# A change to a kernel

A Trainium2 kernel in Tile. Each change is traced through the code before it is run; then its result is given, and at the end why.

## The inputs

From the reference program:

~~~python
D_MODEL = 1024
BATCH = 1
SEQ = 1024
DEPTH = 1
ATTN_WIDTH = D_MODEL // 2
SSM_WIDTH = D_MODEL - ATTN_WIDTH
HEAD_DIM = 64
N_Q_HEADS = ATTN_WIDTH // HEAD_DIM
N_KV_HEADS = 2
Q_PER_KV = N_Q_HEADS // N_KV_HEADS
KV_WIDTH = N_KV_HEADS * HEAD_DIM
WINDOW = 128
BLOCK = 128
SSM_GROUP = 16
N_SSM_GROUPS = SSM_WIDTH // SSM_GROUP
STATE = 64
D_FF = 4 * D_MODEL
IN_WIDTH = ATTN_WIDTH + 2 * KV_WIDTH + SSM_WIDTH
N_MOD = 6
EPS = 1e-6
NEG_INF = -1e30
DT_MIN = 1e-3
DT_MAX = 1e-1
kernel_name = "hymba_swa_s5_sqrelu_adaln"
_drawn_inputs = setup_inputs
def setup_inputs(seed: int = 0) -> dict:
    key = jax.random.key(seed)
    ks = jax.random.split(key, 32)
    f32 = jnp.float32
    def nrm(k, shape, scale):
        return jax.random.normal(k, shape, f32) * scale
    def gain(k, shape):
        return 1.0 + 0.05 * jax.random.normal(k, shape, f32)
    L, G, P, C = DEPTH, N_SSM_GROUPS, STATE, SSM_GROUP
    n_idx = jnp.arange(P, dtype=f32)[None, None, :]
    return {
        "x": nrm(ks[0], (BATCH, SEQ, D_MODEL), 1.0),
        "c": nrm(ks[1], (BATCH, D_MODEL), 1.0),
        "w_ada": nrm(ks[2], (L, D_MODEL, N_MOD * D_MODEL), 0.5 * D_MODEL ** -0.5),
        "b_ada": nrm(ks[3], (L, N_MOD * D_MODEL), 0.02),
        "pre_mix_g": gain(ks[4], (L, D_MODEL)),
        "w_in": nrm(ks[5], (L, D_MODEL, IN_WIDTH), D_MODEL ** -0.5),
        "attn_sinks": nrm(ks[6], (L, N_Q_HEADS), 0.5),
        "lam_re": -0.5 * jnp.exp(0.05 * jax.random.normal(ks[7], (L, G, P), f32)),
        "lam_im": math.pi * n_idx + 0.01 * jax.random.normal(ks[8], (L, G, P), f32),
        "log_dt": jax.random.uniform(ks[9], (L, G), f32, math.log(DT_MIN), math.log(DT_MAX)),
        "b_re": nrm(ks[10], (L, G, P, C), (2.0 * C) ** -0.5),
        "b_im": nrm(ks[11], (L, G, P, C), (2.0 * C) ** -0.5),
        "c_re": nrm(ks[12], (L, G, C, P), (2.0 * P) ** -0.5 * 4.0),
        "c_im": nrm(ks[13], (L, G, C, P), (2.0 * P) ** -0.5 * 4.0),
        "d_skip": nrm(ks[14], (L, SSM_WIDTH), 1.0),
        "w_glu": nrm(ks[15], (L, SSM_WIDTH, SSM_WIDTH), SSM_WIDTH ** -0.5),
        "b_glu": nrm(ks[16], (L, SSM_WIDTH), 0.02),
        "attn_out_g": gain(ks[17], (L, ATTN_WIDTH)),
        "ssm_out_g": gain(ks[18], (L, SSM_WIDTH)),
        "w_out": nrm(ks[19], (L, D_MODEL, D_MODEL), D_MODEL ** -0.5),
        "post_mix_g": gain(ks[20], (L, D_MODEL)),
        "pre_mlp_g": gain(ks[21], (L, D_MODEL)),
        "w_mlp_in": nrm(ks[22], (L, D_MODEL, D_FF), D_MODEL ** -0.5),
        "w_mlp_out": nrm(ks[23], (L, D_FF, D_MODEL), D_FF ** -0.5),
        "post_mlp_g": gain(ks[24], (L, D_MODEL)),
    }
def setup_inputs(seed=0):
    import zlib
    import numpy as np
    out = dict(_drawn_inputs(seed))
    spreads = {}
    factors = {'pre_mix_g': 3.466,
     'attn_sinks': 3.321,
     'lam_re': 8.0,
     'b_glu': 8.0,
     'attn_out_g': 5.806,
     'ssm_out_g': 5.423,
     'post_mix_g': 3.548,
     'pre_mlp_g': 3.499,
     'post_mlp_g': 4.282}
    for name, (base, spread) in spreads.items():
        noise = np.random.default_rng([zlib.crc32(name.encode()), seed]).standard_normal(out[name].shape)
        drawn = base * np.exp(spread * noise) if base else spread * noise
        out[name] = __import__('jax').numpy.asarray(drawn.astype(out[name].dtype))
    for name, factor in factors.items():
        out[name] = (out[name] * factor).astype(out[name].dtype)
    return out
~~~

## The kernel

This version passes the check below. Parts that the changes do not touch are left out, as marked.

~~~python
import math
from contextlib import ExitStack
import concourse.bass as bass
import concourse.tile as tile
from concourse import mybir
from concourse._compat import with_exitstack
from concourse.masks import make_identity
F32 = mybir.dt.float32
F32R = mybir.dt.float32r
BF16 = mybir.dt.bfloat16
AF = mybir.ActivationFunctionType
ALU = mybir.AluOpType
AX = mybir.AxisListType
P = 128
D = 1024
S = 1024
NT = 8
KC = 8
FF = 4096
NF = FF // P
G = 32
CI = 16
NST = 64
W = 512
EPS = 1e-6
BIG = 1e31
SLOPES = [2.0 ** (-(h + 1)) for h in range(8)]
@with_exitstack
def tile_hymba(ctx: ExitStack, tc: tile.TileContext, x, c, w_ada, b_ada, pre_mix_g, w_in,
               attn_sinks, lam_re, lam_im, log_dt, b_re, b_im, c_re, c_im, d_skip, w_glu,
               b_glu, attn_out_g, ssm_out_g, w_out, post_mix_g, pre_mlp_g, w_mlp_in,
               w_mlp_out, post_mlp_g, out, dbg=None):
    nc = tc.nc
    V, A, PL, T, SY = nc.vector, nc.scalar, nc.gpsimd, nc.tensor, nc.sync
    x = x[0].rearrange("(c j) d -> j c d", j=NT)
    out = out[0].rearrange("(c j) d -> j c d", j=NT)
    w_ada, w_in, w_glu, w_out = w_ada[0], w_in[0], w_glu[0], w_out[0]
    w1, w2 = w_mlp_in[0], w_mlp_out[0]
    cp = ctx.enter_context(tc.tile_pool(name="const", bufs=1))
    sp = ctx.enter_context(tc.tile_pool(name="slots", bufs=1))
    pp = ctx.enter_context(tc.tile_pool(name="psum", bufs=1, space=bass.MemoryType.PSUM))
    dp = ctx.enter_context(tc.tile_pool(name="dram", bufs=1, space=bass.MemoryType.DRAM))
    cnt = [0]
    def nm(s):
        cnt[0] += 1
        return f"{s}_{cnt[0]}"
    def ct(shape, dt, name):
        return cp.tile(shape, dt, tag=name, name=nm(name))
    def slot(tag, shape, dt, name):
        return sp.tile(shape, dt, tag=tag, name=nm(name))
    NBANK = {"A": 4, "B": 2, "C": 1, "D": 1}
    def ps(tag, name="ps"):
        return pp.tile([P, 512], F32, tag=tag, name=nm(name), bufs=NBANK[tag])
    rot = [0]
    def psR(tags, name="pr"):
        rot[0] += 1
        return ps(tags[rot[0] % len(tags)], name)
    def mark(name):
        if dbg is not None and "_marks" in dbg:
            dbg["_marks"].append((name, nc.cur_bb.bb.instructions[-1].name))
    def bc(ap, axis, n):
        a = ap.unsqueeze(axis)
        sh = list(a.shape)
        sh[axis] = n
        return a.broadcast_to(sh)
    def f32(ap):
        return ap.bitcast(F32)
    def mm3(ps, lh, ll, rh, rl, first, last):
        T.matmul(ps, lh, rh, start=first, stop=False)
        T.matmul(ps, lh, rl, start=False, stop=False)
        T.matmul(ps, ll, rh, start=False, stop=last)
    def tt(e, o, a, b, op):
        e.tensor_tensor(o, a, b, op=op)
    MUL, ADD, SUB = ALU.mult, ALU.add, ALU.subtract
    vrow = slot("G2S", [P, P], F32, "vrow")
    SY.dma_start(vrow[0:8], c.rearrange("o (r f) -> (o r) f", f=P))
    ident = ct([P, P], F32, "ident")
    make_identity(nc, ident)
    prm = slot("S7", [G, 16, NST], F32, "prm")
    lam = prm[:, 0:2]
    ldt = ct([G, 1], F32, "ldt")
# ... lines 82 to 86 left out
    def small_loads():
        vrow = S5[:, 3840:3968]
        A.dma_start(vrow[0:8], pre_mlp_g.rearrange("o (r f) -> (o r) f", f=P))
        A.dma_start(vrow[8:12], b_glu.rearrange("o (r f) -> (o r) f", f=P))
        for kv in range(2):
            A.dma_start(vrow[12:16, kv * 64:kv * 64 + 64],
                        attn_out_g[0].rearrange("(k i d) -> k i d", k=2, i=4)[kv])
        A.dma_start(vrow[16:20], ssm_out_g.rearrange("o (r f) -> (o r) f", f=P))
        A.dma_start(dsk, d_skip[0].rearrange("(g c) -> g c", c=CI))
        A.dma_start(snk, attn_sinks[0].partition_broadcast(P))
    xn = [slot(f"B{8 + h}", [P, 4, D], F32, "xn") for h in range(2)]
    w_ada_k = w_ada.rearrange("(q p) (s k f) -> p q s k f", p=P, s=6, f=P)
    wur = slot("S4", [P, 2, 512], F32, "wur")
    ad = {}
    def pin(ins):
        tc.keep_in_program_order(ins)
    def load_x(j):
        pin(SY.dma_start(xn[j // 4][:, j % 4, :], x[j]))
    def load_k(k):
        ad[k] = []
        for q in range(2):
            a = slot((("S0", "S1"), ("S2", "S3"), ("S6", "G2S"))[k % 3][q], [P, 4, 2, P], F32, "ad")
            for s in range(2):
                pin(SY.dma_start(a[:, :, s, :], w_ada_k[:, 4 * q:4 * q + 4, s, k, :]))
            ad[k].append(a)
    def load_wu(k):
        pin(SY.dma_start(wur[:, k % 2], w_in[k * P:(k + 1) * P, 768:1280]))
    for j in range(4):
        load_x(j)
    pin(SY.dma_start(vrow[64:112], b_ada.rearrange("o (r f) -> (o r) f", f=P)))
    pin(SY.dma_start(vrow[112:120], pre_mix_g.rearrange("o (r f) -> (o r) f", f=P)))
    load_k(0)
    for k in range(2):
        load_wu(k)
    ones = ct([P, P], F32, "ones")
    V.memset(ones, 1.0)
    sgn = ct([P, 2], F32, "sgn")
    V.memset(sgn[0:64, 0:1], 1.0)
    V.memset(sgn[64:128, 0:1], -1.0)
    V.memset(sgn[0:64, 1:2], -1.0)
    V.memset(sgn[64:128, 1:2], 1.0)
    nhalf = ct([P, 16], F32, "nhalf")
    V.memset(nhalf, -0.5)
    junk = ct([P, D], BF16, "junk")
    vt = ct([P, 84], F32, "vt")
    cT, bT = vt[:, 0:8], vt[:, 8:56]
    g_mix, g_mlp, bglu, g_att, g_ssm = vt[:, 56:64], vt[:, 64:72], vt[:, 72:76], vt[:, 76:80], vt[:, 80:84]
    vps = ps("D")
    T.transpose(vps[:, 0:8], vrow[0:8], ident[0:8, 0:8])
    V.tensor_copy(cT, vps[:, 0:8])
    cact = ct([P, KC], F32, "cact")
    A.activation(cact, cT, AF.Tanh, scale=0.5)
    V.tensor_scalar(cact, cact, 0.5, 0.5, op0=MUL, op1=ADD)
    tt(V, cact, cact, cT, MUL)
    vps = ps("C", "vps")
    T.transpose(vps[:, 0:56], vrow[64:120], ident[64:120, 64:120])
    V.tensor_copy(vt[:, 8:64], vps[:, 0:56])
    bsc = ct([P, 2, KC], F32, "bsc")
    V.tensor_scalar(bsc[:, 0], bT[:, 8:16], 1.0, None, op0=ADD)
    V.tensor_scalar(bsc[:, 1], bT[:, 32:40], 1.0, None, op0=ADD)
    def rsqrt(o, i):
        PL.tensor_scalar(o, i, EPS, None, op0=ADD)
        tt(PL, o, o, nhalf[:, 0:1], ALU.pow)
    mark("SSM parameters")
    pb = prm[:, 2:8]
    dtc = ct([G, 2], F32, "dtc")
    hpi = ct([G, 1], F32, "hpi")
    def params0():
        V.memset(pb[:, 0], math.e)
        tt(PL, dtc[:, 0:1], pb[:, 0, 0:1], ldt, ALU.pow)
        V.tensor_scalar(dtc[:, 1:2], dtc[:, 0:1], 0.5, None, op0=MUL)
        A.activation(pb[:, 1], lam[:, 0], AF.Tanh, scale=dtc[:, 1:2])
        V.tensor_scalar(pb[:, 2], pb[:, 1], -1.0, 1.0, op0=MUL, op1=ADD)
        V.reciprocal(pb[:, 2], pb[:, 2])
        V.scalar_tensor_tensor(pb[:, 2], pb[:, 1], 1.0, pb[:, 2], op0=ADD, op1=MUL)
        V.tensor_scalar(pb[:, 3], lam[:, 1], dtc[:, 0:1], None, op0=MUL)
        MAGIC = 12582912.0
        C1, C2 = 6.28125, 0.0019350051879882812
        C3 = 2 * math.pi - C1 - C2
        V.tensor_scalar(pb[:, 4], pb[:, 3], 1.0 / (2 * math.pi), MAGIC, op0=MUL, op1=ADD)
        V.tensor_scalar(pb[:, 4], pb[:, 4], MAGIC, None, op0=SUB)
        for cc in (C1, C2, C3):
            V.scalar_tensor_tensor(pb[:, 3], pb[:, 4], -cc, pb[:, 3], op0=MUL, op1=ADD)
# ... lines 170 to 172 left out
        A.activation(pb[:, 5], pb[:, 3], AF.Sin)
        A.activation(pb[:, 4], pb[:, 4], AF.Sin, scale=-1.0, bias=hpi)
    par = ct([P, 4, G], F32, "par")
    fr, fi = par[:, 2], par[:, 3]
    def params1():
        pk = prm[:, 8:16].rearrange("p (o h) n -> p o h n", o=4)
# ... lines 179 to 184 left out
        tt(PL, q0, q0, q1, ADD)
        V.tensor_scalar(q2, ar_, -1.0, None, op0=ADD)
        tt(PL, pk[:, 2, 0], q2, lr, MUL)
        tt(PL, q1, ai_, li, MUL)
        tt(PL, pk[:, 2, 0], pk[:, 2, 0], q1, ADD)
        tt(PL, pk[:, 3, 0], ai_, lr, MUL)
        tt(PL, q1, q2, li, MUL)
        tt(PL, pk[:, 3, 0], pk[:, 3, 0], q1, SUB)
        V.reciprocal(q1, q0)
        for o in (2, 3):
            tt(PL, pk[:, o, 0], pk[:, o, 0], q1, MUL)
        V.tensor_copy(pk[:, :, 1], pk[:, :, 0])
        pps = ps("C", "pps")
        for o in range(4):
            T.transpose(pps[:, o * G:(o + 1) * G], pk[:, o].rearrange("p a b -> p (a b)"), ident[0:G, 0:G])
        V.tensor_copy(par, pps[:, 0:4 * G].rearrange("p (o g) -> p o g", o=4))
    mark("pre-mix norm")
    ms = ct([P, NT], F32, "ms")
    rr = ct([P, NT], F32, "rr")
    def norm_x(j):
        t = xn[j // 4][:, j % 4, :]
        A.activation(junk, t, AF.Square, scale=1.0 / 32.0, accum_out=ms[:, j:j + 1])
        rsqrt(rr[:, j:j + 1], ms[:, j:j + 1])
        if j != 2:
            V.tensor_scalar(t, t, rr[:, j:j + 1], None, op0=MUL)
        else:
            A.activation(t, t, AF.Copy, scale=rr[:, j:j + 1])
    def w_split(k):
        wr = wur[:, k % 2]
        A.activation(wuh[:, k, :], wr, AF.Copy)
        tt(PL, wul[:, k, :], wr, f32(wuh[:, k, :]), SUB)
    wuh = slot("B4", [P, KC, 512], F32R, "wuh")
    wul = slot("B5", [P, KC, 512], F32R, "wul")
    for j in range(4):
        norm_x(j)
        if j == 2:
            w_split(0)
    mark("SSM parameters 2")
    S5 = slot("B7", [P, 4096], F32, "s5")
    braw = S5[:, 0:1024].rearrange("p (v g c) -> p v g c", v=2, g=G)
    craw = S5[:, 1024:1536].rearrange("p (q n) -> p q n", q=4)
    def c_loads():
        for h in range(2):
            src = (c_re, c_im)[h][0]
            pin(SY.dma_start(craw[:, :, 64 * h:64 * h + 64], src.rearrange("(q g) c n -> (g c) q n", q=4)))
    bb = S5[:, 2048:3072].rearrange("p (v g c) -> p v g c", v=2, g=G)
    pw = ct([P, 2, 8, G], F32, "pw")
    tw = S5[:, 3584:3840].rearrange("p (s g) -> p s g", s=8)
    def cpow(w, n, E_):
        m = 1
        while m < n:
            a_r, a_i = bc(w[:, 0, m - 1], 1, m), bc(w[:, 1, m - 1], 1, m)
            b_r, b_i = w[:, 0, 0:m], w[:, 1, 0:m]
            o_r, o_i = w[:, 0, m:2 * m], w[:, 1, m:2 * m]
            t = tw[:, 0:m]
            tt(E_, o_r, b_r, a_r, MUL)
            tt(E_, t, b_i, a_i, MUL)
            tt(E_, o_r, o_r, t, SUB)
            tt(E_, o_i, b_r, a_i, MUL)
            tt(E_, t, b_i, a_r, MUL)
            tt(E_, o_i, o_i, t, ADD)
            m *= 2
    def b_loads():
        for h in range(2):
            src = (b_re, b_im)[h][0]
            pin(SY.dma_start(braw[64 * h:64 * h + 64, 0], src.rearrange("g p c -> p g c")))
    def params2():
        A.activation(braw[0:64, 1], braw[64:128, 0], AF.Copy, scale=-1.0)
        A.activation(braw[64:128, 1], braw[0:64, 0], AF.Copy)
        tb = S5[:, 3072:3584].rearrange("p (g c) -> p g c", g=G)
        frb, fib = bc(fr, 2, CI), bc(fi, 2, CI)
        tt(PL, bb[:, 0], braw[:, 0], frb, MUL)
        tt(PL, tb, braw[:, 1], fib, MUL)
        tt(PL, bb[:, 0], bb[:, 0], tb, ADD)
        tt(PL, bb[:, 1], braw[:, 1], frb, MUL)
        tt(PL, tb, braw[:, 0], fib, MUL)
        tt(PL, bb[:, 1], bb[:, 1], tb, SUB)
        V.tensor_copy(pw[:, :, 0], par[:, 0:2])
        cpow(pw, 8, PL)
    def vecs2():
        small_loads()
        vps = ps("C", "vps")
        T.transpose(vps[:, 0:20], S5[0:20, 3840:3968], ident[0:20, 0:20])
        V.tensor_copy(vt[:, 64:84], vps[:, 0:20])
        V.tensor_scalar(bgl, bglu, 0.5, None, op0=MUL)
        V.tensor_scalar(nsk, snk, -1.0, None, op0=MUL)
    bgl = ct([P, 4], F32, "bgl")
    nsk = ct([P, 8], F32, "nsk")
    Ft = slot("B6", [P, G, P], F32, "F")
    def f_group(qg):
        gs = slice(4 * qg, 4 * qg + 4)
        eq = S5[:, 3072:3584].rearrange("p (g s c) -> p g s c", g=4, s=8)
        e2 = S5[:, 3584:4096].rearrange("p (g s c) -> p g s c", g=4, s=8)
        shp = [P, 4, 8, CI]
        pwr = pw[:, 0, :, gs].rearrange("p s g -> p g s").unsqueeze(3).broadcast_to(shp)
        pwi = pw[:, 1, :, gs].rearrange("p s g -> p g s").unsqueeze(3).broadcast_to(shp)
        tt(PL, eq, bc(bb[:, 0, gs], 2, 8), pwr, MUL)
        tt(PL, e2, bc(bb[:, 1, gs], 2, 8), pwi, MUL)
        tt(V, eq, eq, e2, ADD)
        fps = ps("C", "fps")
        for g in range(4):
            T.transpose(fps[:, g * P:(g + 1) * P], eq[:, g].rearrange("p s c -> p (s c)"), ident)
        A.activation(Ft[:, gs].rearrange("p g n -> p (g n)"), fps, AF.Copy)
    mark("startup")
    G1 = ct([P, KC], F32, "G1")
    sh1 = ct([P, KC], F32, "sh1")
    hh = [slot(f"B{0 + h}", [P, KC, 512], F32R, "h1h") for h in range(2)]
    hl = [slot(f"B{2 + h}", [P, KC, 512], F32R, "h1l") for h in range(2)]
    acc1 = slot("G1S", [P, 2, 2, 2 * P], F32, "acc1")
    hf = slot("S5", [P, 2, 512], F32, "hf")
    ups = {}
    def u_step(j, k):
        if k == 0:
            ups[j] = ps("A", "u")
        h, o = j // 4, (j % 4) * P
        mm3(ups[j], hh[h][:, k, o:o + P], hl[h][:, k, o:o + P], wuh[:, k, :], wul[:, k, :],
            k == 0, k == KC - 1)
    def h_step(k, h):
        tp = ps("B", "xt")
        for jj in range(4):
            T.transpose(tp[:, jj * P:(jj + 1) * P], xn[h][:, jj, k * P:(k + 1) * P], ident)
        full = hf[:, k % 2]
        A.activation(full, tp, AF.Identity, scale=G1[:, k:k + 1], bias=sh1[:, k:k + 1])
        A.activation(hh[h][:, k, :], full, AF.Copy)
        tt(V, hl[h][:, k, :], full, f32(hh[h][:, k, :]), SUB)
    load_k(1)
    load_k(2)
    for k in range(KC):
# ... lines 313 to 320 left out
        if k == 7:
            for j in range(4, 8):
                load_x(j)
            c_loads()
        aps = ps("D", "aps")
        accs = [acc1[:, k % 2, q] for q in range(2)]
        for i in range(4):
            for q in range(2):
                src = ad[k][q][:, i].rearrange("p s f -> p (s f)")
                sc = cact[:, 4 * q + i:4 * q + i + 1]
                if i == 0:
                    A.activation(accs[q], src, AF.Copy, scale=sc)
                else:
                    V.scalar_tensor_tensor(accs[q], src, sc, accs[q], op0=MUL, op1=ADD)
        if k:
            tt(V, accs[0], accs[0], accs[1], ADD)
        for s in range(2):
            for q in range(1 if k else 2):
                T.matmul(aps[:, s:s + 1], accs[q][:, s * P:(s + 1) * P], ones[:, 0:1],
                         start=(q == 0), stop=(q == 1 or k > 0))
        V.tensor_scalar(sh1[:, k:k + 1], aps[:, 0:1], bT[:, k:k + 1], None, op0=ADD)
        V.scalar_tensor_tensor(G1[:, k:k + 1], aps[:, 1:2], bsc[:, 0, k:k + 1], g_mix[:, k:k + 1],
                               op0=ADD, op1=MUL)
# ... lines 344 to 357 left out
    def ada_acc(s, tag, raws, ld):
        acc = slot(tag, [P, D], F32, "macc")
        for q in range(KC):
            ab = slot(raws[q % len(raws)], [P, D], F32, "adm")
            ld(SY.dma_start(ab, w_ada_m[q, s]))
            if q == 0:
                V.tensor_scalar(acc, ab, cact[:, 0:1], None, op0=MUL)
            else:
                V.scalar_tensor_tensor(acc, ab, cact[:, q:q + 1], acc, op0=MUL, op1=ADD)
            yield acc
    G2 = ct([P, KC], F32, "G2")
    sh2 = ct([P, KC], F32, "sh2")
    RAWS = ("S3", "S6", "S7", "G2S")
    def mods2():
        for s in (3, 4):
            for acc in ada_acc(s, "G1S", RAWS, pin):
                yield
            mp = ps("D", "mp")
            for k in range(KC):
                T.matmul(mp[:, k:k + 1], acc[:, k * P:(k + 1) * P], ones[:, 0:1], start=True, stop=True)
            if s == 3:
                tt(V, sh2, mp[:, 0:KC], bT[:, 24:32], ADD)
            else:
                tt(V, G2, mp[:, 0:KC], bsc[:, 1], ADD)
                tt(V, G2, G2, g_mlp, MUL)
            yield
    def gate(s, tag, gain, raws, tmp_tag, ld):
        for acc in ada_acc(s, tag, raws, ld):
            yield
        brow = slot(tmp_tag, [1, D], F32, "brow")
        ld(SY.dma_start(brow, b_ada[:, s * D:(s + 1) * D]))
        tt(V, acc[0:1], acc[0:1], brow, ADD)
        gb = slot(tmp_tag, [P, D], F32, "gb")
        ld(SY.dma_start(gb, gain[0].partition_broadcast(P)))
        for h in range(2):
            gp = ps("D", "gp")
            sl = slice(h * 512, h * 512 + 512)
            T.matmul(gp, ones, acc[:, sl], start=True, stop=True)
            tt(V, gb[:, sl], gp, gb[:, sl], MUL)
        V.tensor_copy(acc, gb)
        gates[s] = acc
    gates = {}
    def background():
        yield from mods2()
        yield from gate(2, "G1S", post_mix_g, RAWS, "S3", pin)
    bg = background()
    def bg_steps(n):
        for _ in range(n):
            next(bg, None)
# ... lines 407 to 421 left out
    U = slot("B9", [P, G, P], F32, "U")
# ... lines 423 to 446 left out
    H = st[:, 512:768].rearrange("p (C g) -> p C g", g=G)
# ... lines 448 to 460 left out
    u1, u2 = st[:, 0:G], st[:, G:2 * G]
# ... lines 462 to 480 left out
        tg = S5[:, 3072:3968].rearrange("p (g s c) -> p g s c", g=8, s=7)
# ... lines 482 to 508 left out
    A.activation(Tt, bc(ident, 1, G), AF.Copy, scale=0.0)
# ... lines 510 to 514 left out
    for qg in range(8):
        p_ = qg % 3 == 0
        E_ = PL if p_ else V
# ... lines 518 to 535 left out
        wr = slot("S0", [P, KC, P], F32, "wr")
        whi = slot("S1", [P, KC, P], F32R, "whi")
        wlo = slot("S2", [P, KC, P], F32R, "wlo")
# ... lines 539 to 548 left out
        pq = [ps("A", "pq") for _ in range(2)]
# ... lines 550 to 579 left out
    AB = slot("B0", [P, 4, 1024], F32, "AB")
    SB = AB[:, 0:2].rearrange("p a (u i k) -> p (a u) i k", u=2, i=4)
    Vd = AB[:, 2].rearrange("p (n d) -> p n d", n=8)
    PB = slot("B1", [P, 4, 1024], F32, "PB")
# ... lines 584 to 587 left out
    before = AB[:, 3, 640:768]
# ... lines 589 to 599 left out
    V.tensor_scalar(dtab, rf, rc, None, op0=ADD)
    V.tensor_scalar(tmp, dtab, 0.0, None, op0=ALU.is_lt)
    V.scalar_tensor_tensor(tmp, dtab, 128.0, tmp, op0=ALU.is_ge, op1=ADD)
# ... lines 603 to 605 left out
        tp = ps("B", "vt")
# ... lines 607 to 613 left out
    def unit_heads(t, u):
        return t.rearrange("p (v t i) -> p t v i", v=2, t=2)[:, u % 2]
    def scores(u, hook=None):
# ... lines 617 to 621 left out
        sps = [ps("A", "sc") for _ in range(2)]
        sc = [sps[e // 2][:, 256 * (e % 2) + 128 * k0:256 * (e % 2) + 256] for e in range(4)]
        prev = None
        for i in range(2):
            for t in range(2):
                for kv in range(2):
# ... lines 628 to 634 left out
                    if prev is not None:
                        tc.add_manual_dep(ins.ins, prev.ins.name,
# ... lines 637 to 666 left out
    def probs_t(u):
        Sb = SB[:, u % 4]
        tp = ps("B", "pt")
        for i in range(4):
            T.transpose(tp[:, i * P:(i + 1) * P], Sb[:, i], ident)
        A.activation(PB[:, u % 3, 0:512], tp, AF.Copy)
        if u >= 2:
            e_ = u // 2 >= 8
            src = PB[:, u % 3, 0:512] if e_ else tp
            tt(PL if e_ else V, PB[:, u % 3, 512:1024].rearrange("p (i q) -> p i q", i=4),
               src.rearrange("p (i q) -> p i q", i=4), bc(before, 1, 4), MUL)
    def values(n):
        op = ps("A", "pv")
        for u in (2 * n, 2 * n + 1):
            PT = PB[:, u % 3]
# ... lines 682 to 703 left out
    def glu_w(m):
        wr = wgr[:, m % 2]
        wg = slot("S1", [P, 2, 4, P], F32R, "wg")
        whi, wlo = wg[:, 0], wg[:, 1]
        SY.dma_start(wr, w_glu_m[:, :, m, :])
        A.activation(whi, wr, AF.Copy)
        tt(V, wlo, wr, f32(whi), SUB)
        glw[m] = (whi, wlo)
    def glu(m, h):
        whi, wlo = glw[m]
        gp = ps("D", "gl")
        sl = slice(h * 512, h * 512 + 512)
        for k in range(4):
            mm3(gp, whi[:, k, :], wlo[:, k, :], zh[:, k, sl], zl[:, k, sl], k == 0, k == 3)
        sg = sgb[:, h]
        A.activation(sg, gp, AF.Tanh, scale=0.5, bias=bgl[:, m:m + 1])
        V.tensor_scalar(sg, sg, 0.5, 0.5, op0=MUL, op1=ADD)
        zs = zsb[:, h]
        tt(PL, zs, f32(zh[:, m, sl]), f32(zl[:, m, sl]), ADD)
        tt(PL, sg, sg, zs, MUL)
        A.activation(hd[1][h][:, 0, m], sg, AF.Copy)
        tt(V, hd[1][h][:, 1, m], sg, f32(hd[1][h][:, 0, m]), SUB)
        if m == 0:
            tt(PL, sss[:, sl], sg, sg, MUL)
        else:
            tt(PL, sg, sg, sg, MUL)
            tt(PL, sss[:, sl], sss[:, sl], sg, ADD)
    ra = ct([P, 16], F32, "ra")
    def rms(v, ss):
        rp = ps("D", "rp")
        o = ra[:, 8 * v:8 * v + 8]
        for j in range(NT):
            T.matmul(rp[:, j:j + 1], ss[:, j * P:(j + 1) * P], ones[:, 0:1], start=True, stop=True)
        V.tensor_scalar(o, rp[:, 0:8], 1.0 / W, EPS, op0=MUL, op1=ADD)
        tt(PL, o, o, nhalf[:, 0:8], ALU.pow)
    woh, wol, wor = {}, {}, {}
    def wout_load(v, i):
        wr = wor[v, i] = slot(("S0", "S3", "S1", "S2")[i], [P, D], F32, "wor")
        if v == 0:
            for kv in range(2):
                r0 = (kv * 4 + i) * 64
                SY.dma_start(wr[64 * kv:64 * kv + 64, :], w_out[r0:r0 + 64, :])
        else:
            SY.dma_start(wr, w_out[W + i * P:W + (i + 1) * P, :])
    def wout_hi(v, i):
        A.activation(woh[v][:, i, :], wor[v, i], AF.Copy, scale=(g_att, g_ssm)[v][:, i:i + 1])
    def wout_lo(v, i):
        if (v, i) in [(1, 1), (1, 3)]:
            PL.tensor_scalar(wor[v, i], wor[v, i], (g_att, g_ssm)[v][:, i:i + 1], None, op0=MUL)
            return PL.tensor_tensor(wol[v][:, i, :], wor[v, i], f32(woh[v][:, i, :]), op=SUB)
        return V.scalar_tensor_tensor(wol[v][:, i, :], wor[v, i], (g_att, g_ssm)[v][:, i:i + 1],
                                      f32(woh[v][:, i, :]), op0=MUL, op1=SUB)
    def wol0():
        wol[0] = slot("B5", [P, 4, D], F32R, "wol")
        for i in range(4):
            pin(wout_lo(0, i))
# ... lines 760 to 763 left out
    for n in range(8):
# ... lines 765 to 769 left out
        for u in (2 * n, 2 * n + 1):
            if u + 3 < 16:
                scores(u + 3, wol0 if u + 3 == 15 else None)
            probs_t(u)
        values(n)
# ... lines 775 to 777 left out
        if n == 4:
            rms(1, sss)
            woh[1] = slot("B8", [P, 4, D], F32R, "woh")
            wol[1] = slot("B7", [P, 4, D], F32R, "wol")
            woh[0] = slot("B6", [P, 4, D], F32R, "woh")
            for i in range(4):
                wout_load(1, i)
# ... lines 785 to 789 left out
    mark("output projection")
    h2h = [slot(("B0", "B2")[h], [P, KC, 512], F32R, "h2h") for h in range(2)]
    h2l = [slot(("B1", "B9")[h], [P, KC, 512], F32R, "h2l") for h in range(2)]
    xs = dp.tile([NT, P, D], F32, name="xs")
    m1s = ct([P, 4, NT], F32, "m1s")
    def h2_part(j, mx_):
        h, o = j // 4, (j % 4) * P
        full = slot("S3", [P, KC, P], F32, "h2f")
        for q in range(2):
            tp = psR("BC", "x2t")
            ks = slice(4 * q, 4 * q + 4)
            for i in range(4):
                k = 4 * q + i
                T.transpose(tp[:, i * P:(i + 1) * P], mx_[:, k * P:(k + 1) * P], ident)
            for i in range(4):
                k = 4 * q + i
                A.activation(full[:, k], tp[:, i * P:(i + 1) * P], AF.Identity, scale=G2[:, k:k + 1],
                             bias=sh2[:, k:k + 1])
            V.tensor_copy(h2h[h][:, ks, o:o + P], full[:, ks])
            tt(V, h2l[h][:, ks, o:o + P], full[:, ks], f32(h2h[h][:, ks, o:o + P]), SUB)
    mx = {}
    def po_half(j, v):
        h, o = j // 4, (j % 4) * P
        if v == 1:
            mx[j] = slot(("S6", "S7", "S1")[j % 3], [P, D], F32, "mix")
        for nh in range(2):
            sl = slice(nh * 512, nh * 512 + 512)
            p_ = ps("A", "po")
            for i in range(4):
                T.matmul(p_, hd[v][h][:, 0, i, o:o + P], woh[v][:, i, sl], start=i == 0, stop=False)
                T.matmul(p_, hd[v][h][:, 1, i, o:o + P], woh[v][:, i, sl], start=False, stop=False)
            for i in range(4):
                T.matmul(p_, hd[v][h][:, 0, i, o:o + P], wol[v][:, i, sl], start=False, stop=i == 3)
            if v == 1:
                A.activation(mx[j][:, sl], p_, AF.Copy, scale=ra[:, 8 + j:9 + j])
            else:
                V.scalar_tensor_tensor(mx[j][:, sl], p_, ra[:, j:j + 1], mx[j][:, sl], op0=MUL, op1=ADD)
    po_half(0, 1)
    po_half(1, 1)
    mark("rms, wout")
    rms(0, ssa)
    def rsqrt2(o, i0, i1):
        PL.tensor_scalar(o, i0, i1, EPS, op0=ADD, op1=ADD)
        tt(PL, o, o, nhalf[:, 0:1], ALU.pow)
    def residual(j):
        jc = slice(j, j + 1)
        xin = slot("S4", [P, D], F32, "xin")
        SY.dma_start(xin, x[j])
        mx_ = mx[j]
        if j < NT - 1:
            A.activation(junk, mx_, AF.Square, scale=1.0 / 32.0, accum_out=m1s[:, 0, jc])
            tt(PL, mx_, mx_, g1p, MUL)
            rsqrt(m1s[:, 1, jc], m1s[:, 0, jc])
            V.scalar_tensor_tensor(xin, mx_, m1s[:, 1, jc], xin, op0=MUL, op1=ADD)
            SY.dma_start(xs[j], xin)
            A.activation(junk, xin, AF.Square, scale=1.0 / 32.0, accum_out=m1s[:, 2, jc])
            rsqrt(m1s[:, 3, jc], m1s[:, 2, jc])
            V.tensor_scalar(mx_, xin, m1s[:, 3, jc], None, op0=MUL)
            return
        hv = [slice(0, 512), slice(512, 1024)]
        mg = slot("B8", [P, 4, D], F32, "mg")[:, 0]
        for e, sl in enumerate(hv):
            A.activation(junk[:, sl], mx_[:, sl], AF.Square, scale=1.0 / 32.0, accum_out=mls[:, e:e + 1])
            tt(V, mg[:, sl], mx_[:, sl], g1p[:, sl], MUL)
        rsqrt2(m1s[:, 1, jc], mls[:, 0:1], mls[:, 1:2])
        for e, sl in enumerate(hv):
            V.scalar_tensor_tensor(xin[:, sl], mg[:, sl], m1s[:, 1, jc], xin[:, sl], op0=MUL, op1=ADD)
            A.activation(junk[:, sl], xin[:, sl], AF.Square, scale=1.0 / 32.0, accum_out=mls[:, 2 + e:3 + e])
        SY.dma_start(xs[j], xin)
        rsqrt2(m1s[:, 3, jc], mls[:, 2:3], mls[:, 3:4])
        for sl in hv:
            V.tensor_scalar(mx_[:, sl], xin[:, sl], m1s[:, 3, jc], None, op0=MUL)
    mls = ct([P, 4], F32, "mls")
    for j in range(NT):
        if j >= 2:
            po_half(j, 1)
        po_half(j, 0)
        if j:
            h2_part(j - 1, mx[j - 1])
        residual(j)
    h2_part(NT - 1, mx[NT - 1])
    mark("MLP")
    acc = [slot(("B3", "B4")[h], [P, 4, D], F32, "facc") for h in range(2)]
    fr_ = slot("B8", [P, 4, S], F32, "ftmp")
    w1c = w1.rearrange("(k p) (c f) -> c p k f", p=P, f=P)
    w2c = w2.rearrange("(c p) d -> c p d", p=P)
    w1t = {}
    f2s = {}
    def mlp_w(ci):
        b = ci % 2
        wr = slot("S0", [P, KC, P], F32, "w1r")
        SY.dma_start(wr, w1c[ci])
        whi = slot(("S1", "S5")[b], [P, KC, P], F32R, "w1h")
        wlo = slot("S2" if b == 0 else ("G2S" if ci == 1 else "S4"), [P, KC, P], F32R, "w1l")
        A.activation(whi, wr, AF.Copy)
        tt(V, wlo, wr, f32(whi), SUB)
        w1t[ci] = (whi, wlo)
        t = f2s[ci] = slot("B0" if ci == NF - 1 else ("B7", "B6", "B5")[ci % 3], [P, 4, S], F32R, "f2w2")
        wr2 = slot("S3", [P, D], F32, "w2r")
        SY.dma_start(wr2, w2c[ci])
        A.activation(t[:, 2], wr2, AF.Copy)
        tt(V, t[:, 3], wr2, f32(t[:, 2]), SUB)
    def mlp_in(ci, h):
        b = ci % 2
        whi, wlo = w1t[ci]
        t = f2s[ci]
        sl = slice(h * 512, h * 512 + 512)
        p_ = ps("A", "fi")
        for k in range(KC):
            mm3(p_, whi[:, k, :], wlo[:, k, :], h2h[h][:, k, :], h2l[h][:, k, :], k == 0, k == KC - 1)
        r_, s_ = fr_[:, b, sl], fr_[:, 2 + b, sl]
        A.activation(r_, p_, AF.Relu)
        tt(PL, s_, r_, r_, MUL)
        A.activation(t[:, 0, sl], r_, AF.Square)
        tt(V, t[:, 1, sl], s_, f32(t[:, 0, sl]), SUB)
    m2s = ct([P, 4, NT], F32, "m2s")
    def mlp_out(cs, last):
        for j in range(NT):
            o = j * P
            cols = [slice(0, 512), slice(512, 1024)]
            if last:
                xin = slot(("S0", "S4", "S6", "S7")[j % 4], [P, D], F32, "xo")
                SY.dma_start(xin, xs[j])
                if j == NT - 1:
                    cols = [slice(0, 512), slice(512, 768), slice(768, 1024)]
            for e_, sl in enumerate(cols):
                p_ = psR("BBCD", "fo")[:, 0:sl.stop - sl.start]
                for e, ci in enumerate(cs):
                    t = f2s[ci]
                    mm3(p_, t[:, 0, o:o + P], t[:, 1, o:o + P], t[:, 2, sl], t[:, 3, sl], e == 0, e == len(cs) - 1)
                a = acc[j // 4][:, j % 4, sl]
                if cs[0] == 0:
                    A.activation(a, p_, AF.Copy)
                else:
                    tt(V, a, a, p_, ADD)
                if last:
                    A.activation(junk[:, sl], a, AF.Square, scale=1.0 / 32.0, accum_out=m2s[:, e_, j:j + 1])
                    ag = fr_[:, j % 4, sl]
                    tt(V if j == NT - 1 else PL, ag, a, g2p[:, sl], MUL)
            if last:
                r_ = m2s[:, 3, j:j + 1]
                if j == NT - 1:
                    tt(PL, m2s[:, 0, j:j + 1], m2s[:, 0, j:j + 1], m2s[:, 1, j:j + 1], ADD)
                rsqrt2(r_, m2s[:, 0, j:j + 1], m2s[:, len(cols) - 1, j:j + 1])
                for sl in cols[::-1]:
                    V.scalar_tensor_tensor(xin[:, sl], fr_[:, j % 4, sl], r_, xin[:, sl], op0=MUL, op1=ADD)
                    SY.dma_start(out[j][:, sl], xin[:, sl])
    mlp_w(0)
    mlp_w(1)
    for h in range(2):
        for ci in range(2):
            mlp_in(ci, h)
    for b in range(NF // 2 - 2):
        mlp_w(2 * b + 2)
        mlp_in(2 * b + 2, 0)
        mlp_in(2 * b + 2, 1)
        if b == 1:
            for _ in gate(5, "G2S", post_mlp_g, ("S6",), "S7", lambda i: i):
                pass
            g2p = gates[5]
        mlp_out([2 * b, 2 * b + 1], False)
        mlp_w(2 * b + 3)
        mlp_in(2 * b + 3, 0)
        mlp_in(2 * b + 3, 1)
    for ci in (NF - 2, NF - 1):
        mlp_w(ci)
        mlp_in(ci, 0)
        mlp_in(ci, 1)
    mlp_out([NF - 4, NF - 3, NF - 2, NF - 1], True)
_INS = ['x', 'c', 'w_ada', 'b_ada', 'pre_mix_g', 'w_in', 'attn_sinks', 'lam_re', 'lam_im', 'log_dt',
        'b_re', 'b_im', 'c_re', 'c_im', 'd_skip', 'w_glu', 'b_glu', 'attn_out_g', 'ssm_out_g', 'w_out',
        'post_mix_g', 'pre_mlp_g', 'w_mlp_in', 'w_mlp_out', 'post_mlp_g']
_OUTS = [((1, 1024, 1024), 'float32')]
def kernel(**inputs):
    import numpy as _np
    import concourse.bacc as _bacc
    import concourse.tile as _tile
    from concourse import mybir as _mybir
    from concourse.bass_utils import run_bass_kernel_spmd as _run
    nc = _bacc.Bacc("TRN2", target_bir_lowering=False, num_devices=1)
    arrays, args = {}, []
    for name in _INS:
        a = _np.ascontiguousarray(inputs[name])
        arrays[f"in_{name}_dram"] = a
        args.append(nc.dram_tensor(f"in_{name}_dram", a.shape, _mybir.dt.from_np(a.dtype), kind="ExternalInput").ap())
    for i, (shape, dtype) in enumerate(_OUTS):
        dt = _mybir.dt.from_np(_np.dtype(dtype))
        args.append(nc.dram_tensor(f"out_{i}_dram", shape, dt, kind="ExternalOutput").ap())
    with _tile.TileContext(nc, schedule_with_timeline_sim=True) as tc:
        tile_hymba(tc, *args)
    r = _run(nc, [arrays], core_ids=[0])
    got = tuple(r.results[0][f"out_{i}_dram"] for i in range(len(_OUTS)))
    return got[0]
~~~

## The check

Each version is built for the chip and then run in the instruction-level simulator with its race detector on. The run must end, and the outputs must be finite and agree with the reference within bounds. A version can fail by a data race, a semaphore race, a deadlock, NaN or inf, wrong values, a read of memory that it has not written, or a refusal by the build. The simulator fills memory that was never written with NaN and refuses most reads of bytes that still belong to an earlier tile. Tile gives a tile its slot at its first write; tiles of one tag take their slots in the order in which the code first writes them, while other ready work may be reordered; a deadlock over slots is found when the kernel is built.

## Change 1, to the kernel above

~~~diff
--- before.py
+++ after.py
@@ -860,102 +860,174 @@
         for sl in hv:
             V.tensor_scalar(mx_[:, sl], xin[:, sl], m1s[:, 3, jc], None, op0=MUL)
     mls = ct([P, 4], F32, "mls")
+    bg = gate(5, "G2S", post_mlp_g, ("S0",), "S2", lambda i: i)
     for j in range(NT):
+        for _ in range(2 if j else 0):
+            next(bg, None)
         if j >= 2:
             po_half(j, 1)
         po_half(j, 0)
         if j:
             h2_part(j - 1, mx[j - 1])
         residual(j)
+    for _ in bg:
+        pass
+    g2d = dp.tile([P, D], F32, name="g2d")
+    SY.dma_start(g2d, gates[5])
     h2_part(NT - 1, mx[NT - 1])
     mark("MLP")
-    acc = [slot(("B3", "B4")[h], [P, 4, D], F32, "facc") for h in range(2)]
-    fr_ = slot("B8", [P, 4, S], F32, "ftmp")
+    NP_ = NF // 2 - 2
+    acct = [slot(("B3", "B4", "B5")[h], [P, 2, 4, 512], F32, "facc") for h in range(3)]
+    acc = [acct[k // 2][:, k % 2] for k in range(6)]
     w1c = w1.rearrange("(k p) (c f) -> c p k f", p=P, f=P)
-    w2c = w2.rearrange("(c p) d -> c p d", p=P)
-    w1t = {}
-    f2s = {}
-    def mlp_w(ci):
+    w2c = w2.rearrange("(c p) (l d) -> c p l d", p=P, l=2)
+    opt = [slot(f"B{6 + i}", [P, 2, 2, 2, 512], F32R, "ops") for i in range(3)]
+    op6 = [slot(("S6", "S7")[e], [P, 2, 512], F32R, "ops") for e in range(2)]
+    ops = [[opt[k // 2][:, k % 2, e] for e in range(2)] for k in range(6)] + [op6]
+    rng = [slot(t, [P, 2, 512], F32, "ring") for t in ("S3", "G1S", "G2S", "S0")]
+    ring = [rng[0][:, 0], rng[0][:, 1], rng[1][:, 0], rng[1][:, 1], rng[2][:, 1], rng[3][:, 1]]
+    tmpc, B12 = rng[2][:, 0], rng[3][:, 0]
+    def raw(ci, h):
+        return ring[(4 * (ci // 2) + 2 * (ci % 2) + h) % 6]
+    w1t, f2s = {}, {}
+    def mlp_w1(ci):
         b = ci % 2
-        wr = slot("S0", [P, KC, P], F32, "w1r")
+        whi = slot(("S1", "S5")[b], [P, KC, P], F32R, "w1h")
+        tg = "S2" if b == 0 else ("B7" if ci == 1 else "S4")
+        wr = slot(tg, [P, KC, P], F32, "w1r")
         SY.dma_start(wr, w1c[ci])
-        whi = slot(("S1", "S5")[b], [P, KC, P], F32R, "w1h")
-        wlo = slot("S2" if b == 0 else ("G2S" if ci == 1 else "S4"), [P, KC, P], F32R, "w1l")
         A.activation(whi, wr, AF.Copy)
+        wlo = slot(tg, [P, KC, P], F32R, "w1l")
         tt(V, wlo, wr, f32(whi), SUB)
         w1t[ci] = (whi, wlo)
-        t = f2s[ci] = slot("B0" if ci == NF - 1 else ("B7", "B6", "B5")[ci % 3], [P, 4, S], F32R, "f2w2")
-        wr2 = slot("S3", [P, D], F32, "w2r")
-        SY.dma_start(wr2, w2c[ci])
-        A.activation(t[:, 2], wr2, AF.Copy)
-        tt(V, t[:, 3], wr2, f32(t[:, 2]), SUB)
     def mlp_in(ci, h):
-        b = ci % 2
         whi, wlo = w1t[ci]
-        t = f2s[ci]
-        sl = slice(h * 512, h * 512 + 512)
         p_ = ps("A", "fi")
         for k in range(KC):
             mm3(p_, whi[:, k, :], wlo[:, k, :], h2h[h][:, k, :], h2l[h][:, k, :], k == 0, k == KC - 1)
-        r_, s_ = fr_[:, b, sl], fr_[:, 2 + b, sl]
+        r_ = raw(ci, h)
         A.activation(r_, p_, AF.Relu)
-        tt(PL, s_, r_, r_, MUL)
-        A.activation(t[:, 0, sl], r_, AF.Square)
-        tt(V, t[:, 1, sl], s_, f32(t[:, 0, sl]), SUB)
+        tt(PL, r_, r_, r_, MUL)
+    def parts(hi, lo, src):
+        A.activation(hi, src, AF.Copy)
+        tt(V, lo, src, f32(hi), SUB)
+    def hi_lo(k, e, src=None):
+        o = ops[k][e]
+        parts(o[:, 0], o[:, 1], f32(o[:, 1]) if src is None else src)
+    def combine(p):
+        F11, F12, F21, F22 = [raw(2 * p + j, h) for h in range(2) for j in range(2)]
+        E_ = [dict(P=PL, V=V)[c] for c in "PPVPPPVP"]
+        lo = lambda k, e: f32(ops[k][e][:, 1])
+        B11, B21, B22 = lo(0, 1), lo(1, 1), lo(2, 1)
+        for o, j, l in ((B11, 0, 0), (B21, 1, 0), (B12, 0, 1), (B22, 1, 1)):
+            SY.dma_start(o, w2c[2 * p + j, :, l, :])
+        tt(E_[4], lo(4, 1), B12, B11, SUB)
+        hi_lo(0, 1)
+        tt(E_[6], lo(6, 1), B22, B12, SUB)
+        tt(E_[5], lo(5, 1), B22, lo(4, 1), SUB)
+        tt(E_[7], lo(3, 1), B21, lo(5, 1), SUB)
+        hi_lo(1, 1)
+        for k in (5, 4, 6, 2, 3):
+            hi_lo(k, 1)
+        hi_lo(0, 0, F11)
+        hi_lo(1, 0, F12)
+        tt(E_[0], lo(4, 0), F21, F22, ADD)
+        tt(E_[1], lo(5, 0), lo(4, 0), F11, SUB)
+        tt(E_[2], lo(6, 0), F11, F21, SUB)
+        tt(E_[3], lo(2, 0), F12, lo(5, 0), SUB)
+        for k in (5, 4, 6, 2):
+            hi_lo(k, 0)
+        hi_lo(3, 0, F22)
+    VIA = ((0, 1), (1, 1), (5, 1), (4, 1), (6, 1), (2, 1), (3, 1))
+    seen = set()
+    def collect(p_, k, t, n):
+        a = acc[n][:, t]
+        if (n, t) not in seen:
+            seen.add((n, t))
+            A.activation(a, p_, AF.Copy)
+        elif (k, t) in VIA:
+            A.activation(tmpc, p_, AF.Copy)
+            tt(PL, a, a, tmpc, ADD)
+        else:
+            tt(V, a, a, p_, ADD)
+    def pair_out():
+        for k, into in ((0, (0, 1)), (1, (0,)), (5, (1,)), (4, (4,)), (6, (5,)), (2, (2,)), (3, (3,))):
+            (ah, al), (bh, bl) = [(o[:, 0], o[:, 1]) for o in ops[k]]
+            for t in range(4):
+                q = psR("BBCD", "fo")
+                sl = slice(t * P, (t + 1) * P)
+                mm3(q, ah[:, sl], al[:, sl], bh, bl, True, True)
+                for n in into:
+                    collect(q, k, t, n)
+    def join(t):
+        a11, u2, a12, a21, p5, u3 = [acc[n][:, t] for n in range(6)]
+        tt(PL, u3, u3, u2, ADD)
+        tt(V, a12, a12, u2, ADD)
+        tt(V, a12, a12, p5, ADD)
+        tt(PL, a21, a21, u3, ADD)
+        tt(PL, u3, u3, p5, ADD)
+        for j, l, o in ((t, 0, a11), (t, 1, a12), (t + 4, 0, a21), (t + 4, 1, u3)):
+            res[j, l] = o
+    res = {}
     m2s = ct([P, 4, NT], F32, "m2s")
-    def mlp_out(cs, last):
+    def plain(ci):
+        t = f2s[ci] = slot("B0" if ci == NF - 1 else ("B6", "B8", "B7")[ci % 4], [P, 4, S], F32R, "f2w2")
+        for h in range(2):
+            sl = slice(512 * h, 512 * h + 512)
+            parts(t[:, 0, sl], t[:, 1, sl], raw(ci, h))
+        SY.dma_start(f32(t[:, 3]), w2c[ci].rearrange("p l d -> p (l d)"))
+        parts(t[:, 2], t[:, 3], f32(t[:, 3]))
+    def mlp_last(cs):
+        ag_ = slot("B2", [P, 4, S], F32, "ag")
+        g2p = slot("S5", [P, D], F32, "g2p")
+        SY.dma_start(g2p, g2d)
         for j in range(NT):
             o = j * P
             cols = [slice(0, 512), slice(512, 1024)]
-            if last:
-                xin = slot(("S0", "S4", "S6", "S7")[j % 4], [P, D], F32, "xo")
-                SY.dma_start(xin, xs[j])
-                if j == NT - 1:
-                    cols = [slice(0, 512), slice(512, 768), slice(768, 1024)]
+            xin = slot(("S0", "S4", "S2", "S1")[j % 4], [P, D], F32, "xo")
+            SY.dma_start(xin, xs[j])
+            if j == NT - 1:
+                cols = [slice(0, 512), slice(512, 768), slice(768, 1024)]
             for e_, sl in enumerate(cols):
                 p_ = psR("BBCD", "fo")[:, 0:sl.stop - sl.start]
                 for e, ci in enumerate(cs):
                     t = f2s[ci]
                     mm3(p_, t[:, 0, o:o + P], t[:, 1, o:o + P], t[:, 2, sl], t[:, 3, sl], e == 0, e == len(cs) - 1)
-                a = acc[j // 4][:, j % 4, sl]
-                if cs[0] == 0:
-                    A.activation(a, p_, AF.Copy)
-                else:
-                    tt(V, a, a, p_, ADD)
-                if last:
-                    A.activation(junk[:, sl], a, AF.Square, scale=1.0 / 32.0, accum_out=m2s[:, e_, j:j + 1])
-                    ag = fr_[:, j % 4, sl]
-                    tt(V if j == NT - 1 else PL, ag, a, g2p[:, sl], MUL)
-            if last:
-                r_ = m2s[:, 3, j:j + 1]
-                if j == NT - 1:
-                    tt(PL, m2s[:, 0, j:j + 1], m2s[:, 0, j:j + 1], m2s[:, 1, j:j + 1], ADD)
-                rsqrt2(r_, m2s[:, 0, j:j + 1], m2s[:, len(cols) - 1, j:j + 1])
-                for sl in cols[::-1]:
-                    V.scalar_tensor_tensor(xin[:, sl], fr_[:, j % 4, sl], r_, xin[:, sl], op0=MUL, op1=ADD)
-                    SY.dma_start(out[j][:, sl], xin[:, sl])
-    mlp_w(0)
-    mlp_w(1)
+                l = sl.start // 512
+                a = res[j, l][:, sl.start - 512 * l:sl.stop - 512 * l]
+                tt(V, a, a, p_, ADD)
+                A.activation(junk[:, sl], a, AF.Square, scale=1.0 / 32.0, accum_out=m2s[:, e_, j:j + 1])
+                ag = ag_[:, j % 4, sl]
+                tt(V if j == NT - 1 else PL, ag, a, g2p[:, sl], MUL)
+            r_ = m2s[:, 3, j:j + 1]
+            if j == NT - 1:
+                tt(PL, m2s[:, 0, j:j + 1], m2s[:, 0, j:j + 1], m2s[:, 1, j:j + 1], ADD)
+            rsqrt2(r_, m2s[:, 0, j:j + 1], m2s[:, len(cols) - 1, j:j + 1])
+            for sl in cols[::-1]:
+                V.scalar_tensor_tensor(xin[:, sl], ag_[:, j % 4, sl], r_, xin[:, sl], op0=MUL, op1=ADD)
+                SY.dma_start(out[j][:, sl], xin[:, sl])
+    def pair_in(p):
+        for ci in (2 * p, 2 * p + 1):
+            mlp_w1(ci)
+            mlp_in(ci, 0)
+            mlp_in(ci, 1)
+    mlp_w1(0)
+    mlp_w1(1)
     for h in range(2):
         for ci in range(2):
             mlp_in(ci, h)
-    for b in range(NF // 2 - 2):
-        mlp_w(2 * b + 2)
-        mlp_in(2 * b + 2, 0)
-        mlp_in(2 * b + 2, 1)
-        if b == 1:
-            for _ in gate(5, "G2S", post_mlp_g, ("S6",), "S7", lambda i: i):
-                pass
-            g2p = gates[5]
-        mlp_out([2 * b, 2 * b + 1], False)
-        mlp_w(2 * b + 3)
-        mlp_in(2 * b + 3, 0)
-        mlp_in(2 * b + 3, 1)
-    for ci in (NF - 2, NF - 1):
-        mlp_w(ci)
-        mlp_in(ci, 0)
-        mlp_in(ci, 1)
-    mlp_out([NF - 4, NF - 3, NF - 2, NF - 1], True)
+    for p in range(NP_):
+        combine(p)
+        pair_in(p + 1)
+        pair_out()
+    plain(NF - 4)
+    plain(NF - 3)
+    pair_in(NP_ + 1)
+    for t in range(4):
+        join(t)
+    plain(NF - 2)
+    plain(NF - 1)
+    mlp_last([NF - 4, NF - 3, NF - 2, NF - 1])
 _INS = ['x', 'c', 'w_ada', 'b_ada', 'pre_mix_g', 'w_in', 'attn_sinks', 'lam_re', 'lam_im', 'log_dt',
         'b_re', 'b_im', 'c_re', 'c_im', 'd_skip', 'w_glu', 'b_glu', 'attn_out_g', 'ssm_out_g', 'w_out',
         'post_mix_g', 'pre_mlp_g', 'w_mlp_in', 'w_mlp_out', 'post_mlp_g']
~~~

### Trace

**Step 1. The diff, in order (one hunk).**
- `bg = gate(5, "G2S", ..., ("S0",), "S2", ...)` moves into the residual loop, two steps per trip for j ≥ 1. It touches tags G2S, S0, S2 and PSUM tag D.
- `gates[5]` is parked in a new DRAM tile `g2d` [128, 1024].
- `acc` becomes six [128, 4, 512] views in B3, B4, B5. `fr_` is removed.
- New `opt` (B6, B7, B8), `op6` (S6, S7) and `rng` (S3, G1S, G2S, S0), which give `ring`, `tmpc`, `B12`.
- `mlp_w1` puts `wr` and then `wlo` under one tag `tg` (S2, B7 or S4).
- `mlp_in` squares in place in `raw(ci, h)`.
- New `parts`, `hi_lo`, `combine`, `collect`, `pair_out`, `join`: a seven-product scheme over pairs of chunks, PSUM tags B, B, C, D.
- `plain` uses B6, B8, B7, B0. `mlp_last` uses B2, S5, and S0, S4, S2, S1.
- The driver loop runs p = 0..13.

**Step 2. The moved gate.** `ada_acc` yields 8 times. Trips j = 1..4 take all eight. The first step of j = 5 runs the tail (`brow`, then `gb`, both in S2) and sets `gates[5]`. Can `ab` in S0 block? Each `ab` is read once by its VectorE step before the next is written. The earlier S0 tile is `wor[.., 0]`, read by `wout_hi` and `wout_lo`; their calls are partly left out (lines 760 to 789). `brow` has its last read in `tt(V, acc[0:1], acc[0:1], brow, ADD)`, which does not need `gb`. The G2S tile is last read by `SY.dma_start(g2d, gates[5])`, before `tmpc` or `ring[4]` is written. This chain has no cycle.

**Step 3. `mlp_w1`, ci = 0.** The pool is `sp = ... tc.tile_pool(name="slots", bufs=1)`, and `slot` passes only the tag, so each tag has one slot. With b = 0, `tg = "S2"`. The lines are:
- `wr = slot(tg, [P, KC, P], F32, "w1r")`, first written by `SY.dma_start(wr, w1c[0])`; it takes the S2 slot after `gb` is released.
- `A.activation(whi, wr, AF.Copy)` reads `wr` and writes S1.
- `wlo = slot(tg, [P, KC, P], F32R, "w1l")` is a second tile of tag S2.
- `tt(V, wlo, wr, f32(whi), SUB)` is the first write of `wlo` and also a read of `wr`.

Can `wlo` get its slot? A tile gets its slot at its first write, here the subtraction. The only S2 slot belongs to `wr` until all of its accessors are done, and the subtraction is one of them. The subtraction waits for the release of `wr`, and the release waits for the subtraction. The old code avoided this with `wr` in S0 and `wlo` in S2, G2S or S4. The cycle is closed on itself and holds on any schedule.

**Step 4. The same function on other trips.** ci = 1: `tg = "B7"`, the same pair of tiles in one slot. ci = 3, 15, 31: `tg = "S4"`. ci = 2, 16, 30: `tg = "S2"`. All 32 calls hold the cycle. For ci = 1 the B7 order is `wol[1]`, `wr`, `wlo`, then `opt[1]`, first written in `combine(0)` after both `mlp_in(1, h)`; that order adds no second cycle.

**Step 5. Space.** Per partition, `acct` is 2·4·512·4 = 16384 B, `opt` is 2·2·2·512·4 = 16384 B, `op6` and `rng` are 4096 B, `g2p` is 4096 B. These match the old B and S sizes. G1S held `macc` of 4096 B. No tag grows, and PSUM tags are unchanged.

**Step 6. The ring.** `raw` index = (4p + 2(ci%2) + h) % 6. Pair 0 uses 0, 1, 2, 3; pair 1 uses 4, 5, 0, 1; pair 2 uses 2, 3, 4, 5. `combine(p)` reads pair p before `pair_in(p + 1)` overwrites, in code order on long-lived tiles that Tile tracks. At the end pair 14 uses 56%6 = 2, 3, 4, 5, read by `plain(28)` and `plain(29)` before pair 15 writes 0, 1, 2, 3. Every slot is written by the Relu before its first read.

**Step 7. The algebra of `combine`.** F11 = raw(2p, 0), F12 = raw(2p+1, 0), F21 = raw(2p, 1), F22 = raw(2p+1, 1). S1 = F21+F22 (k4), S2 = S1−F11 (k5), S3 = F11−F21 (k6), S4 = F12−S2 (k2). T1 = B12−B11 (k4), T3 = B22−B12 (k6), T2 = B22−T1 (k5), and k3 gets B21−T2. Each read of a low half precedes the `hi_lo` that overwrites it: B11 is read for T1 before `hi_lo(0, 1)`, B21 before `hi_lo(1, 1)`, and `lo(5, 0)` feeds S4 before the loop over (5, 4, 6, 2). Then acc0 = P1+P2, acc1 = P1+P6, acc4 = P5, acc5 = P7, acc2 = P3, acc3 = F22·(B21−T2). `join` gives C12 = P3+U2+P5, C21 = acc3+U2+P7, and C22 = U2+P7+P5, with `a21` reading `u3` before `p5` is added. These are the Winograd sums, and the signs agree.

**Step 8. Operands.** `collect` sends PSUM to GpSimd only through `tmpc` in SBUF; the Trainium skill, PSUM — Partial Sum Buffer, states that GpSimd cannot touch PSUM, and `tt(PL, a, a, tmpc, ADD)` has SBUF operands only. `tt(V, a, a, p_, ADD)` has one PSUM input. The DMAs into `f32(...)` views are fp32 to fp32, so no cast is asked of the SP queue. Whether the builder accepts an F32R tile written through an fp32 view, the Trainium skill does not say; each half read by `mm3` is rewritten by `parts` under the F32R name first.

**Step 9. Tail slots.** `plain(28)` takes B6, `plain(29)` B8, `plain(30)` B7, `plain(31)` B0. The `opt` tiles are last read in `pair_out` of p = 13. B0 (`h2h[0]`) and B2 (`h2h[1]`) are last read in `mlp_in(31, h)`. `xin` in S0 follows `rng[3]`, whose last read is `raw(29, 1)`. `g2p` in S5 follows `whi` of ci = 31. All releases precede the new first writes.

**Step 10. Weighing.** The ring, the algebra, the space and the tail slots close. The fault of step 3 is certain on every schedule: `tt(V, wlo, wr, f32(whi), SUB)` needs the single slot of its tag while reading the tile that holds it. It is met at `mlp_w1(0)`. The forecast is a deadlock over slots, found when the kernel is built.

Verdict before the run: it deadlocks (chance of passing: 3 in 100).

### Result

The version deadlocked.

~~~text
DeadlockException: Deadlock detected!
Tile f2w2_988_8261 (needed by I-8266, InstDMACopy from kernel.py::978) is waiting for a slot of tag 'B0' of pool 'slots' (bufs=1); all of that tag's slots are held by h2h_327_2803.
Tile xo_991_8272 (needed by I-8273, InstDMACopy from kernel.py::988) is waiting for a slot of tag 'S0' of pool 'slots' (bufs=1); all of that tag's slots are held by ring_431_3613.
Tile w1l_435_3619 (needed by I-3620, InstTensorTensor from kernel.py::73) is waiting for a slot of tag 'S2' of pool 'slots' (bufs=1); all of that tag's slots are held by w1r_434_3616.
Tile w1l_438_3625 (needed by I-3626, InstTensorTensor from kernel.py::73) is waiting for a slot of tag 'B7' of pool 'slots' (bufs=1); all of that tag's slots are held by w1r_437_3622.
Tile f2w2_975_8097 (needed by I-8102, InstDMACopy from kernel.py::978) is waiting for a slot of tag 'B6' of pool 'slots' (bufs=1); all of that tag's slots are held by ops_423_3605.
Tile f2w2_976_8105 (needed by I-8110, InstDMACopy from kernel.py::978) is waiting for a slot of tag 'B8' of pool 'slots' (bufs=1); all of that tag's slots are held by ops_425_3607.
Tile w1h_448_3835 (needed by I-3838, InstActivation from kernel.py::899) is waiting for a slot of tag 'S5' of pool 'slots' (bufs=1); all of that tag's slots are held by w1h_436_3621.
If the tiles on a line above must be live at the same time, raise bufs= for their tag or give some of them another tag.
  line 1050, in kernel: with _tile.TileContext(nc, schedule_with_timeline_sim=True) as tc:
~~~

## Why change 1 failed

Another version passed the same check. Against the failing version (the hunks that bear on the fault; 4 others are left out):

~~~diff
--- before.py
+++ after.py
@@ -884,60 +884,57 @@
     opt = [slot(f"B{6 + i}", [P, 2, 2, 2, 512], F32R, "ops") for i in range(3)]
     op6 = [slot(("S6", "S7")[e], [P, 2, 512], F32R, "ops") for e in range(2)]
     ops = [[opt[k // 2][:, k % 2, e] for e in range(2)] for k in range(6)] + [op6]
-    rng = [slot(t, [P, 2, 512], F32, "ring") for t in ("S3", "G1S", "G2S", "S0")]
-    ring = [rng[0][:, 0], rng[0][:, 1], rng[1][:, 0], rng[1][:, 1], rng[2][:, 1], rng[3][:, 1]]
-    tmpc, B12 = rng[2][:, 0], rng[3][:, 0]
+    s0 = slot("S0", [P, 2, 512], F32, "ring")
+    rng = [slot(t, [P, 2, 512], F32, "ring") for t in ("G2S", "S4")]
+    ring = [rng[0][:, 0], rng[0][:, 1], s0[:, 1], slot("PW", [P, 512], F32, "ring"), rng[1][:, 0], rng[1][:, 1]]
+    w1r, tmpc = s0[:, 0].rearrange("p (k f) -> p k f", k=4), slot("JK", [P, 512], F32, "tmpc")
     def raw(ci, h):
         return ring[(4 * (ci // 2) + 2 * (ci % 2) + h) % 6]
-    w1t, f2s = {}, {}
+    w1t, w2t, f2s = {}, {}, {}
     def mlp_w1(ci):
-        b = ci % 2
-        whi = slot(("S1", "S5")[b], [P, KC, P], F32R, "w1h")
-        tg = "S2" if b == 0 else ("B7" if ci == 1 else "S4")
-        wr = slot(tg, [P, KC, P], F32, "w1r")
-        SY.dma_start(wr, w1c[ci])
-        A.activation(whi, wr, AF.Copy)
-        wlo = slot(tg, [P, KC, P], F32R, "w1l")
-        tt(V, wlo, wr, f32(whi), SUB)
-        w1t[ci] = (whi, wlo)
-    def mlp_in(ci, h):
-        whi, wlo = w1t[ci]
-        p_ = ps("A", "fi")
+        w1t[ci] = []
+        for g in (2 * ci, 2 * ci + 1):
+            t = slot("B7" if g == 3 else ("S2", "S5", "S1")[g % 3], [P, 2, 4, P], F32R, "w1")
+            SY.dma_start(w1r, w1c[ci][:, 4 * (g % 2):4 * (g % 2) + 4])
+            parts(t[:, 0], t[:, 1], w1r)
+            w1t[ci].append(t)
+    def mlp_w2(ci):
+        w2t[ci] = slot(("S3", "G1S")[ci % 2], [P, 2, 512], F32, "w2r")
+        SY.dma_start(w2t[ci], w2c[ci])
+    def mlp_in(ci, hs):
+        p_ = {h: ps("A", "fi") for h in hs}
         for k in range(KC):
-            mm3(p_, whi[:, k, :], wlo[:, k, :], h2h[h][:, k, :], h2l[h][:, k, :], k == 0, k == KC - 1)
-        r_ = raw(ci, h)
-        A.activation(r_, p_, AF.Relu)
-        tt(PL, r_, r_, r_, MUL)
+            w = w1t[ci][k // 4]
+            for h in hs:
+                mm3(p_[h], w[:, 0, k % 4], w[:, 1, k % 4], h2h[h][:, k, :], h2l[h][:, k, :], k == 0, k == KC - 1)
+        for h in hs:
+            r_ = raw(ci, h)
+            A.activation(r_, p_[h], AF.Relu)
+            tt(PL, r_, r_, r_, MUL)
     def parts(hi, lo, src):
         A.activation(hi, src, AF.Copy)
         tt(V, lo, src, f32(hi), SUB)
-    def hi_lo(k, e, src=None):
-        o = ops[k][e]
-        parts(o[:, 0], o[:, 1], f32(o[:, 1]) if src is None else src)
     def combine(p):
+        def pt(k, e, src):
+            parts(ops[k][e][:, 0], ops[k][e][:, 1], src)
         F11, F12, F21, F22 = [raw(2 * p + j, h) for h in range(2) for j in range(2)]
-        E_ = [dict(P=PL, V=V)[c] for c in "PPVPPPVP"]
-        lo = lambda k, e: f32(ops[k][e][:, 1])
-        B11, B21, B22 = lo(0, 1), lo(1, 1), lo(2, 1)
-        for o, j, l in ((B11, 0, 0), (B21, 1, 0), (B12, 0, 1), (B22, 1, 1)):
-            SY.dma_start(o, w2c[2 * p + j, :, l, :])
-        tt(E_[4], lo(4, 1), B12, B11, SUB)
-        hi_lo(0, 1)
-        tt(E_[6], lo(6, 1), B22, B12, SUB)
-        tt(E_[5], lo(5, 1), B22, lo(4, 1), SUB)
-        tt(E_[7], lo(3, 1), B21, lo(5, 1), SUB)
-        hi_lo(1, 1)
-        for k in (5, 4, 6, 2, 3):
-            hi_lo(k, 1)
-        hi_lo(0, 0, F11)
-        hi_lo(1, 0, F12)
-        tt(E_[0], lo(4, 0), F21, F22, ADD)
-        tt(E_[1], lo(5, 0), lo(4, 0), F11, SUB)
-        tt(E_[2], lo(6, 0), F11, F21, SUB)
-        tt(E_[3], lo(2, 0), F12, lo(5, 0), SUB)
-        for k in (5, 4, 6, 2):
-            hi_lo(k, 0)
-        hi_lo(3, 0, F22)
+        (B11, B12), (B21, B22) = [[w2t[2 * p + j][:, l] for l in range(2)] for j in range(2)]
+        for k, src in ((0, B11), (1, B21), (2, B22)):
+            pt(k, 1, src)
+        tt(PL, B11, B12, B11, SUB)
+        tt(PL, B12, B22, B12, SUB)
+        tt(PL, B22, B22, B11, SUB)
+        tt(PL, B21, B21, B22, SUB)
+        for k, src in ((5, B22), (4, B11), (6, B12), (3, B21)):
+            pt(k, 1, src)
+        for k, src in ((3, F22), (0, F11), (1, F12)):
+            pt(k, 0, src)
+        tt(PL, F22, F21, F22, ADD)
+        tt(PL, F21, F11, F21, SUB)
+        tt(PL, F11, F22, F11, SUB)
+        tt(PL, F12, F12, F11, SUB)
+        for k, src in ((5, F11), (4, F22), (6, F21), (2, F12)):
+            pt(k, 0, src)
     VIA = ((0, 1), (1, 1), (5, 1), (4, 1), (6, 1), (2, 1), (3, 1))
     seen = set()
     def collect(p_, k, t, n):
~~~

The pool is opened with `bufs=1`, so each tag has one slot. In `mlp_w1(0)`, `wr = slot(tg, ..., "w1r")` takes S2 at its DMA. `wlo = slot(tg, ..., "w1l")` asks for the same slot at its first write, `tt(V, wlo, wr, f32(whi), SUB)`, which also reads `wr`. A tile is released only after all its accessors, so the subtraction waits on itself. The message names it: `w1l_435_3619`, needed by I-3620, waits for S2, held by `w1r_434_3616`; `w1l_438_3625` at I-3626 repeats it in B7 for ci = 1. The rule comes from `bufs=1` in the code and from the message: tiles that must be live at the same time need more `bufs` or another tag. The other five waits (B0, S0, B6, B8, S5) follow: their holders have accessors downstream of the blocked subtractions, as `w1h_436_3621` is read by I-3626 itself.

The original kernel was protected by keeping `wr` in S0 and `wlo` in S2, G2S or S4. The passing version cures the fault: `w1r` is a view of the long-lived `s0` tile, and `parts(t[:, 0], t[:, 1], w1r)` writes both halves into one tile `t` of S2, S5, S1 or B7, so source and destination never share a tag.

On a chip. The build stops while the instructions are being ordered, so no program exists and nothing reaches a chip.

The trace in hindsight. Step 3 decided it: one slot per tag, and the subtraction that first writes `wlo` while reading `wr`. Step 4 also named the B7 twin for ci = 1 that the message lists. Step 2 rested partly on left-out lines for the calls of `wout_hi` and `wout_lo`; no wait in the message concerns the moved gate. The doubt of step 8, fp32 views writing into F32R tiles, stays open for the stages after scheduling: those writes were traced without a refusal (the message names the DMA of `plain`, I-8266), and the build then stopped at the deadlock. The passing version removed those writes from `combine`; its `plain` is not printed. The ring and algebra of steps 6 and 7 were not run in this form.

To carry over. When a change reassigns tags in a `bufs=1` pool, check every instruction that first writes a tile: where the tag has only one slot, none of its inputs may be another tile of the same tag.
